# A change to a kernel

A Trainium2 kernel in Tile. Each change is traced through the code before it is run; then its result is given, and at the end why.

## The inputs

From the reference program:

~~~python
D_MODEL = 1024
BATCH = 1
SEQ = 1024
DEPTH = 2
DEC_BATCH = 8
DEC_SEQ = 16
PAST_LEN = 1024
CHUNK = 64
Q_BLOCK = 128
N_EVEN = (DEPTH + 1) // 2
N_ODD = DEPTH // 2
D_A = D_MODEL
D_B = D_MODEL
CONV_W = 31
HB_DK = 128
HB_HEADS = D_B // HB_DK
HB_DV = D_B // HB_HEADS
D_C = 2 * D_MODEL
HC_HEADS = 16
HC_DIM = D_C // HC_HEADS // 2
IN_EVEN = 3 * D_A + 4 * D_B
IN_ODD = 4 * D_C
ALPHA = (2.0 * DEPTH) ** 0.25
BETA = (8.0 * DEPTH) ** -0.25
EPS = 1e-5
kernel_name = "hybrid_stream_conv_hgrn2_diffattn_step"
_drawn_inputs = setup_inputs
def setup_inputs(seed: int = 0) -> dict:
    key = jax.random.key(seed)
    ks = jax.random.split(key, 24)
    nrm = jax.random.normal
    f32 = jnp.float32
    return {
        "x_prompt": nrm(ks[0], (BATCH, SEQ, D_MODEL), f32),
        "x_sample": nrm(ks[1], (DEC_BATCH, DEC_SEQ, D_MODEL), f32),
        "state_conv": 0.5 * nrm(ks[2], (N_EVEN, DEC_BATCH, CONV_W - 1, D_A), f32),
        "state_hgrn": 0.5 * nrm(ks[3], (N_EVEN, DEC_BATCH, HB_HEADS, HB_DK, HB_DV), f32),
        "cache_k": nrm(ks[4], (N_ODD, DEC_BATCH, PAST_LEN, HC_HEADS, 2 * HC_DIM), f32),
        "cache_v": nrm(ks[5], (N_ODD, DEC_BATCH, PAST_LEN, HC_HEADS, 2 * HC_DIM), f32),
        "w_in_even": nrm(ks[6], (N_EVEN, D_MODEL, IN_EVEN), f32) * D_MODEL ** -0.5,
        "w_out_even": nrm(ks[7], (N_EVEN, D_A + D_B, D_MODEL), f32) * (D_A + D_B) ** -0.5 * BETA,
        "conv_w": nrm(ks[8], (N_EVEN, CONV_W, D_A), f32) * CONV_W ** -0.5,
        "conv_b": 0.01 * nrm(ks[9], (N_EVEN, D_A), f32),
        "conv_ln_g": 1.0 + 0.02 * nrm(ks[10], (N_EVEN, D_A), f32),
        "conv_ln_b": 0.02 * nrm(ks[11], (N_EVEN, D_A), f32),
        "hgrn_lb_logits": nrm(ks[12], (N_EVEN, D_B), f32),
        "hgrn_norm_g": 1.0 + 0.02 * nrm(ks[13], (N_EVEN, HB_DV), f32),
        "w_in_odd": nrm(ks[14], (N_ODD, D_MODEL, IN_ODD), f32) * D_MODEL ** -0.5,
        "w_out_odd": nrm(ks[15], (N_ODD, D_C, D_MODEL), f32) * D_C ** -0.5 * BETA,
        "lam_q1": 0.1 * nrm(ks[16], (N_ODD, HC_DIM), f32),
        "lam_k1": 0.1 * nrm(ks[17], (N_ODD, HC_DIM), f32),
        "lam_q2": 0.1 * nrm(ks[18], (N_ODD, HC_DIM), f32),
        "lam_k2": 0.1 * nrm(ks[19], (N_ODD, HC_DIM), f32),
        "subln_g": 1.0 + 0.02 * nrm(ks[20], (N_ODD, 2 * HC_DIM), f32),
        "post_ln_g": 1.0 + 0.02 * nrm(ks[21], (DEPTH, D_MODEL), f32),
        "post_ln_b": 0.02 * nrm(ks[22], (DEPTH, D_MODEL), f32),
    }
def setup_inputs(seed=0):
    import zlib
    import numpy as np
    out = dict(_drawn_inputs(seed))
    spreads = {}
    factors = {'state_hgrn': 8.0,
     'conv_b': 8.0,
     'conv_ln_g': 28.996,
     'conv_ln_b': 25.907,
     'hgrn_norm_g': 23.623,
     'lam_q1': 3.073,
     'lam_q2': 3.058,
     'subln_g': 32.041}
    for name, (base, spread) in spreads.items():
        noise = np.random.default_rng([zlib.crc32(name.encode()), seed]).standard_normal(out[name].shape)
        drawn = base * np.exp(spread * noise) if base else spread * noise
        out[name] = __import__('jax').numpy.asarray(drawn.astype(out[name].dtype))
    for name, factor in factors.items():
        out[name] = (out[name] * factor).astype(out[name].dtype)
    return out
~~~

## The kernel

This version passes the check below. Parts that the changes do not touch are left out, as marked.

~~~python
import math
from contextlib import ExitStack
import concourse.bass as bass
import concourse.tile as tile
from concourse import mybir
from concourse._compat import with_exitstack
F32 = mybir.dt.float32
F32R = mybir.dt.float32r
AF = mybir.ActivationFunctionType
ALU = mybir.AluOpType
AX = mybir.AxisListType
PSUM = bass.MemoryType.PSUM
P = 128
D = 1024
KT = D // P
TP = 1024
NS = 8
SQ = 16
T = TP + NS * SQ
NT = T // P
G = 3
GW = T // G
CONVW = 31
HB = 8
HC = 16
# ... lines 26 to 29 left out
LAM_INIT = 0.8 - 0.6 * math.exp(-0.3 * 1)
NEG = -1.0e30
class Ctx:
    pass
def f32(ap):
    return ap.bitcast(F32)
def split(c, src, hi, lo, lo_eng=None):
    nc = c.nc
    nc.scalar.copy(hi, src)
    (lo_eng or nc.vector).tensor_tensor(lo, src, f32(hi), ALU.subtract)
class WStream:
    def __init__(self, c, raw_bufs=2, split_bufs=2):
        self.c, self.items, self.ahead = c, [], raw_bufs
        c.wraw = c.outer.enter_context(c.tc.tile_pool(name="wraw", bufs=raw_bufs))
        c.wsp = c.outer.enter_context(c.tc.tile_pool(name="wsp", bufs=split_bufs))
        self.raw, self.parts, self.pos = {}, {}, 0
    def add_cols(self, w, col, eng):
        self.items.append((w[:, col : col + P].rearrange("(k p) n -> p k n", p=P), eng))
    def add_rows(self, w, row, eng):
        self.items.append((w[row : row + P, :], eng))
    def add_half(self, w, k, n, eng):
        self.items.append(
            (w[k * P : (k + 2) * P, n * 512 : (n + 1) * 512].rearrange("(b p) e -> p b e", p=P), eng)
        )
    def _load(self, i):
        if i in self.raw or i >= len(self.items) or i < self.pos:
            return
        t = self.c.wraw.tile([P, D], F32, tag="raw", name="w_raw")
        src = self.items[i][0]
        dst = t if len(src.shape) == 2 else t.rearrange("p (k n) -> p k n", k=src.shape[1])
        self.c.nc.sync.dma_start(out=dst, in_=src)
        self.raw[i] = t
    def _split(self, i):
        if i in self.parts or i >= len(self.items):
            return
        self._load(i)
        t = self.raw.pop(i)
        hi = self.c.wsp.tile([P, D], F32R, tag="wh", name="w_hi")
        lo = self.c.wsp.tile([P, D], F32R, tag="wl", name="w_lo")
        split(self.c, t, hi, lo, self.items[i][1])
        self.parts[i] = (hi, lo)
# ... lines 71 to 73 left out
    def get(self):
        i = self.pos
        self._split(i)
        self._load(i + 1)
        self._split(i + 1)
        self.pos = i + 1
        for n in range(i + 2, i + 2 + self.ahead):
# ... lines 81 to 87 stand in the diff
        next(gens[i][0], None)
    for g, _ in gens:
        for _ in g:
            pass
def pri(c, gen, offset):
    while True:
        if offset:
            with c.tc.high_priority(offset):
                r = next(gen, gen)
        else:
            r = next(gen, gen)
# ... lines 99 to 104 stand in the diff
            inst.ins, c.marks[-c.pace].ins.name,
            mybir.DependencyInfo(mybir.DependencyClass.NoSync, mybir.DependencyReason.DATA), reason="pace",
        )
def dense(c, w, g):
    nc = c.nc
    wh, wl = w
    ps = c.pdn.tile([P, GW], F32, tag="dn", name="dn")
    xh, xl = c.xh[g], c.xl[g]
    for k in range(KT):
        kk = slice(k * P, (k + 1) * P)
# ... lines 115 to 118 left out
        nc.tensor.matmul(ps, lhsT=wl[:, kk], rhs=xh[:, k, :], start=False, stop=(k == KT - 1))
    return ps
def transpose_x(c, src, i):
    nc = c.nc
    g, o = divmod(i, G)
    for half in range(2):
        ps = c.ptr.tile([P, 4, P], F32, tag="tr", name="xT_ps")
# ... lines 126 to 132 left out
def alloc_x(c, pool):
    c.xh = [pool.tile([P, KT, GW], F32R, name=f"xh{g}") for g in range(G)]
    c.xl = [pool.tile([P, KT, GW], F32R, name=f"xl{g}") for g in range(G)]
# ... lines 136 to 141 left out
def norm_rows(c, zt):
    nc = c.nc
    st = c.tsm.tile([P, 2, 6], F32, tag="lns", name="bn_st")
    for h in range(2):
        nc.vector.bn_stats(out=st[:, h, :], in_=zt[:, h * 512 : (h + 1) * 512])
    mv = c.tsm.tile([P, 2], F32, tag="lnm", name="bn_mv")
    nc.vector.bn_aggr(out=mv, in_=st)
    r = rstd_of(c, c.tsm, mv[:, 1:2], 1, "lnr")
    nc.vector.scalar_tensor_tensor(zt, zt, mv[:, 0:1], c.lng[:, 0, :], ALU.subtract, ALU.mult)
    nc.vector.scalar_tensor_tensor(zt, zt, r, c.lng[:, 1, :], ALU.mult, ALU.add)
def branch_a(c, j, a):
    nc = c.nc
    u = c.tu.tile([P, 30 + TP + NS * 46], F32, tag="u", name="u")
    c.u[j] = u
    us = u[:, 30 + TP :].rearrange("p (s r) -> p s r", r=46)
# ... lines 157 to 161 left out
    wg = c.ws.get()
    sg = []
    for g in range(G):
        pg = dense(c, wg, g)
        s = c.tg.tile([P, GW], F32, tag="sg", name="sg")
        nc.scalar.activation(s, pg, AF.Sigmoid)
        sg.append(s)
        yield
    ps = c.ptr.tile([P, 2, 120], F32, tag="tr", name="st_ps")
# ... lines 171 to 173 left out
    wa = c.ws.get()
    for g in range(G):
        pa = dense(c, wa, g)
        n = GW if g < 2 else TP - 2 * GW
        nc.vector.tensor_tensor(u[:, 30 + g * GW : 30 + g * GW + n], pa[:, :n], sg[g][:, :n], ALU.mult)
        if g == 2:
            nc.vector.tensor_tensor(
                us[:, :, 30:46],
                pa[:, n:].rearrange("p (s r) -> p s r", r=SQ),
                sg[g][:, n:].rearrange("p (s r) -> p s r", r=SQ),
                ALU.mult,
            )
        yield
def conv_branch(c, j, a):
    nc = c.nc
    u = c.u.pop(j)
    us = u[:, 30 + TP :].rearrange("p (s r) -> p s r", r=46)
    cv = c.tcv.tile([P, T], F32, tag="cv", name="cv")
    cs = cv[:, TP:].rearrange("p (s r) -> p s r", r=SQ)
    for k in range(CONVW):
        wk = c.vec[:, j, k : k + 1]
        if k == 0:
            nc.vector.tensor_scalar(cv[:, :TP], u[:, 0:TP], wk, c.vec[:, j, 31:32], ALU.mult, ALU.add)
            nc.vector.tensor_scalar(cs, us[:, :, 0:SQ], wk, c.vec[:, j, 31:32], ALU.mult, ALU.add)
        else:
            nc.vector.scalar_tensor_tensor(cv[:, :TP], u[:, k : k + TP], wk, cv[:, :TP], ALU.mult, ALU.add)
            nc.vector.scalar_tensor_tensor(cs, us[:, :, k : k + SQ], wk, cs, ALU.mult, ALU.add)
        if k == 3:
            ps = c.ptr.tile([P, 3, P], F32, tag="tr", name="cb_ps")
            cc = c.tst.tile([P, 2, 120], F32, tag="cc", name="cc")
            nc.gpsimd.tensor_copy(cc.rearrange("p b (s r) -> p (b s) r", r=30), us[:, :, 16:46])
            nc.tensor.transpose(out=ps[:30, 2, :], in_=u[:, TP : TP + 30], identity=c.ident)
# ... lines 206 to 226 left out
def branch_b(c, j, a):
# ... lines 228 to 253 left out
    for g in range(G):
        ps = dense(c, w, g)
        vt = c.tg.tile([P, GW], F32, tag="vt", name="vt")
# ... lines 257 to 277 left out
def hgrn_head(c, j, a):
# ... lines 279 to 283 left out
    for g in range(G):
# ... lines 285 to 288 left out
        def level(idx, qq):
            for ch in range(3):
                for b in range(4):
                    t0 = ch * P + 32 * b
# ... lines 293 to 302 left out
        for i in range(7):
            L = 1 << i
            if L <= 16:
                level(i + 1, q)
            elif L == 32:
                for ch in range(prompt):
                    for b in (0, 2):
                        t0 = ch * P + 32 * b
# ... lines 311 to 317 left out
            else:
                for ch in range(prompt):
                    t0 = ch * P
# ... lines 321 to 324 left out
            nb = n // (2 * L)
# ... lines 326 to 372 left out
            po = c.pos.tile([P, P], F32, tag="os", name="o_ps")
# ... lines 374 to 377 left out
            pst = c.pos.tile([P, P], F32, tag="os", name="s_ps")
# ... lines 379 to 387 left out
            po = c.pos.tile([P, P], F32, tag="os", name="os_ps")
# ... lines 389 to 406 left out
                ps = c.pos.tile([P, 2, P], F32, tag="os", name="sn_ps")
# ... lines 408 to 428 left out
        c.late.append(lambda g=g, o=o, z=z: hgrn_out(c, j, g, o, z))
        yield
def hgrn_out(c, j, g, o, z):
    nc = c.nc
    pt = c.ptr.tile([P, 3, P], F32, tag="tr", name="oT_ps")
    for ch in range(3):
        nc.tensor.transpose(out=pt[:, ch, :], in_=o[:, ch, :], identity=c.ident)
    ob = c.to.tile([P, GW], F32, tag="obT", name="obT")
    nc.vector.scalar_tensor_tensor(ob, pt.rearrange("p c t -> p (c t)"), c.hng, z, ALU.mult, ALU.mult)
    nc.gpsimd.dma_start(out=c.m_d[g][D + j * P : D + (j + 1) * P, :], in_=ob)
# ... lines 439 to 442 left out
def channel_stat(c, out, src, func, **kw):
    nc = c.nc
    for g in range(G):
        sl = slice(g * GW, (g + 1) * GW)
        ps = c.pos.tile([P, GW], F32, tag="os", name="stat_ps")
        nc.tensor.matmul(ps, lhsT=c.ones_d, rhs=src[:, sl], start=True, stop=True)
        nc.scalar.activation(out[:, sl], ps, func, **kw)
def conv_norm(c):
# ... lines 451 to 453 left out
    yield
    for j in range(KT):
# ... lines 456 to 464 left out
        yield
# ... lines 466 to 468 left out
    for j in range(KT):
# ... lines 470 to 473 left out
        yield
def branch_a_out(c, j, a):
    nc = c.nc
    w = c.ws.get()
    gj, bj = c.vec[:, j, 32:33], c.vec[:, j, 33:34]
    for g in range(G):
        cn = c.tf.tile([P, GW], F32, tag="f", name="cn")
        nc.sync.dma_start(out=cn, in_=c.conv_d[j][:, g * GW : (g + 1) * GW])
        ps = dense(c, w, g)
        z = c.tz.tile([P, GW], F32, tag="z", name="za")
        silu_psum(c, z, ps)
        s = c.tk.tile([P, GW], F32, tag="k", name="cs")
# ... lines 486 to 490 left out
        yield
def load_m(c, g, k, w=GW):
    m = c.tm.tile([P, GW], F32, tag="m", name="m")
    c.nc.sync.dma_start(out=m[:, :w], in_=c.m_d[g][k * P : (k + 1) * P, :w])
    return m
def split_m(c, m):
    mh = c.tm.tile([P, GW], F32R, tag="mh", name="mh")
    ml = c.tm.tile([P, GW], F32R, tag="ml", name="ml")
    split(c, m, mh, ml)
    return mh, ml
def out_even(c, a):
    nc = c.nc
    order = [(g, k) for g in range(G) for k in EVEN_K]
    ms = {}
    def stage(i):
        if i < len(order) and i not in ms:
            ms[i] = load_m(c, *order[i])
    parts = {}
    stage(0)
    stage(1)
    for i, (g, k) in enumerate(order):
        first, last = k == EVEN_K[0], k == EVEN_K[-1]
        if first:
            acc = [[c.pac.tile([P, 512], F32, tag=f"ac{t}{n}", name="acc") for n in range(2)] for t in range(3)]
        for n in (i, i + 1):
            if n < len(order) and n not in parts:
                stage(n)
                parts[n] = split_m(c, ms.pop(n))
        stage(i + 2)
        mh, ml = parts.pop(i)
        wh, wl = c.ws.get()
        for t in range(3):
            tt = slice(t * P, (t + 1) * P)
            for n in range(2):
                sl = slice(n * 512, (n + 1) * 512)
                ps = acc[t][n]
                nc.tensor.matmul(ps, lhsT=mh[:, tt], rhs=wh[:, sl], start=first, stop=False)
                nc.tensor.matmul(ps, lhsT=mh[:, tt], rhs=wl[:, sl], start=False, stop=False)
                nc.tensor.matmul(ps, lhsT=ml[:, tt], rhs=wh[:, sl], start=False, stop=last)
        if not last:
# ... lines 531 to 537 stand in the diff
                sl = slice(n * 512, (n + 1) * 512)
                nc.vector.scalar_tensor_tensor(zt[:, sl], xr[:, sl], ALPHA, acc[t][n], ALU.mult, ALU.add)
            norm_rows(c, zt)
            nc.sync.dma_start(out=c.x1_d[ti], in_=zt)
            transpose_x(c, zt, ti)
EVEN_K = list(range(KT, 2 * KT)) + list(range(KT))
def even_layer(c, a):
    nc, tc = c.nc, c.tc
    with ExitStack() as es:
        pool = lambda name, bufs, **kw: es.enter_context(tc.tile_pool(name=name, bufs=bufs, reuse_waits="tile", **kw))
        alloc_x(c, pool("xin", 1))
        c.pdn, c.ptr = pool("pdn", 2, space=PSUM), pool("ptr", 2, space=PSUM)
        with tc.tile_pool(name="xld", bufs=3, reuse_waits="tile") as xld:
            xts = []
            for i in range(NT):
                if i == 3:
                    c.ws.prime()
                xt = xld.tile([P, D], F32, tag="xt", name="xt")
                nc.sync.dma_start(out=xt, in_=c.x_rows(i))
                transpose_x(c, xt, i)
        c.plev, c.pos = pool("plev", 1, space=PSUM), pool("pos", 2, space=PSUM)
        cst = pool("cst0", 1)
        c.csum = cst.tile([P, T], F32, name="csum")
        c.vec = cst.tile([P, KT, 36], F32, name="vec")
# ... lines 562 to 573 left out
        nc.gpsimd.memset(c.ones_d, 1.0 / D)
        for t in c.att + c.att_s:
            nc.gpsimd.memset(t, 0.0)
        with tc.tile_pool(name="vr", bufs=1, side="right", reuse_waits="tile") as vp:
            vr = vp.tile([36, D], F32, name="vr")
            nc.sync.dma_start(out=vr[0:31, :], in_=a.conv_w[0])
            for i, v in enumerate((a.conv_b, a.conv_ln_g, a.conv_ln_b, a.hgrn_lb_logits)):
                nc.sync.dma_start(out=vr[31 + i : 32 + i, :], in_=v)
            nc.sync.dma_start(out=vr[35:36, 0:P], in_=a.hgrn_norm_g)
            vps = c.ptr.tile([P, KT, 36], F32, tag="tr", name="vec_ps")
            for j in range(KT):
                n = 36 if j == 0 else 35
                nc.tensor.transpose(out=vps[:, j, :n], in_=vr[:n, j * P : (j + 1) * P], identity=c.ident[:n, :n])
# ... lines 587 to 590 left out
        mx, ex, sm = (cst.tile([P, HB], F32, name=n) for n in ("mx", "ex", "sm"))
# ... lines 592 to 594 left out
        nc.vector.reciprocal(sm, ex)
        nc.vector.tensor_tensor(ex, ex, sm, ALU.mult)
# ... lines 597 to 605 left out
        for j in range(HB):
            weave((branch_b(c, j, a), 12), (pri(c, conv_branch(c, j, a), int(OPT["conv_pri"])), 31), (flusher(c), 4))
            if j + 2 < KT:
                weave((pri(c, hgrn_head(c, j, a), int(OPT["lev_pri"])), HGRN_STEPS), (branch_a(c, j + 2, a), 6))
            elif j == HB - 2:
                run(hgrn_head(c, j, a))
        gates = (x for j in range(KT) for x in branch_a_out(c, j, a))
        weave((pri(c, hgrn_head(c, HB - 1, a), int(OPT["lev_pri"])), HGRN_STEPS), (conv_norm(c), 17))
# ... lines 614 to 616 left out
    alloc_x(c, c.x1T.enter_context(tc.tile_pool(name="x1T", bufs=1, reuse_waits="tile")))
    with ExitStack() as es:
        pool = lambda name, bufs, **kw: es.enter_context(tc.tile_pool(name=name, bufs=bufs, reuse_waits="tile", **kw))
        c.tm, c.tz2, c.tsm = pool("tm", 3), pool("tz2", 2), pool("tsm", 3)
        c.lng = pool("lngp", 1).tile([P, 2, D], F32, name="lng")
        nc.gpsimd.dma_start(out=c.lng[:, 0, :], in_=a.post_ln_g[0].partition_broadcast(P))
        nc.gpsimd.dma_start(out=c.lng[:, 1, :], in_=a.post_ln_b[0].partition_broadcast(P))
        c.pac, c.ptr = pool("pac", 1, space=PSUM), pool("ptr", 2, space=PSUM)
        out_even(c, a)
def run(g):
    for _ in g:
        pass
def head_of(c, h):
    return c.heads.setdefault(h, Ctx())
def odd_keys(c, h, a):
    nc = c.nc
    hd = head_of(c, h)
    hd.ks = ks = [c.tqk.tile([P, TP], F32R, tag="ks", name="ks") for _ in range(2)]
    hd.kl = kl = c.tqk2.tile([P, TP], F32R, tag="kl", name="kl")
    w = c.ws.get()
    for g in range(G):
        ps = dense(c, w, g)
        n = GW if g < 2 else TP - 2 * GW
        sl = slice(g * GW, g * GW + n)
# ... lines 641 to 653 left out
        nb = 3 if g < 2 else 2
# ... lines 655 to 660 left out
def odd_values(c, h, a):
# ... lines 662 to 665 left out
    for g in range(G):
        ps = dense(c, w, g)
        vt = c.tst.tile([P, GW], F32, tag="kt", name="vt")
# ... lines 669 to 677 left out
def odd_queries(c, h, a):
# ... lines 679 to 682 left out
    for g in range(G):
        ps = dense(c, w, g)
        n = GW if g < 2 else TP - 2 * GW
        sl = slice(g * GW, g * GW + n)
# ... lines 687 to 697 left out
def odd_order():
    if OPT["ord"] == "qkv":
        first = [("q", 0), ("k", 0), ("v", 0), ("q", 1)]
        steps = [[("k", h + 1), ("v", h + 1), ("q", h + 2)] for h in range(HC)]
    elif OPT["ord"] == "kqv":
        first = [("k", 0), ("q", 0), ("v", 0), ("k", 1)]
        steps = [[("q", h + 1), ("v", h + 1), ("k", h + 2)] for h in range(HC)]
    else:
        first = [("k", 0), ("v", 0), ("q", 0)]
        steps = [[("k", h + 1), ("v", h + 1), ("q", h + 1)] for h in range(HC)]
    return first, [[x for x in s if x[1] < HC] for s in steps]
# ... lines 709 to 713 left out
def prompt_attention(c, h, a):
# ... lines 715 to 720 left out
    def scores(qb):
# ... lines 722 to 726 left out
        both = c.psc.tile([P, 2, 512], F32, tag="sc", name="sc") if nh == 1 and OPT["both"] else None
        for m in range(2):
            r = slice(64 * m, 64 * m + 64)
            if nh == 1 and OPT["small"]:
                sc = c.ptr.tile([P, 512], F32, tag="tr", name="sc1").unsqueeze(1)
            else:
                sc = c.psc.tile([P, 2, 512], F32, tag="sc", name="sc") if both is None else both[:, m : m + 1, :]
# ... lines 734 to 742 left out
            if both is None:
                nc.vector.memset(sc[0:64, nh - 1, w - 64 : w], NEG)
                nc.vector.tensor_reduce(nm[:, m : m + 1], sc[:, :nh, :w], AX.XY, ALU.max, negate=True)
            elif m == 1:
                nc.vector.memset(both[0:64, :, w - 64 : w], NEG)
                nc.vector.tensor_reduce(nm, both[:, :, :w], AX.X, ALU.max, negate=True)
            ps.append(sc)
        for m in range(2):
            p = c.tp.tile([P, TP], F32, tag="p", name="p")
# ... lines 752 to 756 left out
        cc = c.tsm.tile([P, 1], F32, tag="cc", name="cc")
# ... lines 758 to 762 left out
    acc = {}
    def turn(qb, k0, p):
        kn = min(4, qb + 1 - k0)
        pt = c.ptr.tile([P, 4, P], F32, tag="tr", name="pT_ps")
        for b in range(kn):
            nc.tensor.transpose(out=pt[:, b, :], in_=p[:, (k0 + b) * P : (k0 + b + 1) * P], identity=c.ident)
        pts = c.tpt.tile([P, 4, P], F32, tag="pt", name="pt")
        (nc.scalar.copy if k0 == 0 else nc.vector.tensor_copy)(pts[:, :kn, :], pt[:, :kn, :])
        return lambda: values(qb, k0, kn, pts)
    def values(qb, k0, kn, pts):
        if k0 == 0:
            acc[qb] = c.ppv.tile([P, P], F32, tag="pv", name="pv")
        po = acc[qb]
        for b in range(kn):
            nc.tensor.matmul(po, lhsT=pts[:, b, :], rhs=v[:, k0 + b, :], start=(k0 + b == 0), stop=(k0 + b == qb))
        if k0 + kn == qb + 1:
            acc.pop(qb)
            nc.scalar.copy(ob[:, qb, :], po)
            sq = c.to.tile([P, P], F32, tag="sq", name="sq")
            nc.scalar.activation(sq, ob[:, qb, :], AF.Square, accum_out=ss[:, qb : qb + 1])
    la = int(OPT["la"])
    ready, due = {}, []
    for qb in range(TP // P + la):
        if qb < TP // P:
            ready[qb] = scores(qb)
            yield
        if qb == 3:
            flush(c)
        if qb >= la:
            p = ready.pop(qb - la)
            for k0 in range(0, qb - la + 1, 4):
                due.append(turn(qb - la, k0, p))
                if len(due) > int(OPT["lag"]):
                    due.pop(0)()
                yield
    for f in due:
        f()
    rl = c.tsm.tile([P, 8], F32, tag="rl", name="rl")
# ... lines 801 to 806 left out
    nc.gpsimd.tensor_tensor(ob, ob, ss.unsqueeze(2).broadcast_to([P, 8, P]), ALU.mult)
    c.late.append(lambda: attention_out(c, h, ob))
    yield
def attention_out(c, h, ob):
    nc = c.nc
    for half in range(2):
        pt = c.ptr.tile([P, 4, P], F32, tag="tr", name="oT_ps")
# ... lines 814 to 818 left out
def odd_gate(c, h, a):
    nc = c.nc
    w = c.ws.get()
    for g in range(G):
        n = GW if g < 2 else TP - 2 * GW
        o = c.tg.tile([P, GW], F32, tag="o", name="o")
        nc.sync.dma_start(out=o[:, :n], in_=c.o_d[h][:, g * GW : g * GW + n])
        ps = dense(c, w, g)
        s = c.tg.tile([P, GW], F32, tag="sg", name="sg")
# ... lines 828 to 834 stand in the diff
class Decode:
    N = 4 * NS
    def __init__(self, c, a, pool):
        self.c, self.a = c, a
        nc = c.nc
        self.qbd = pool("qbd", 1).tile([P, 4, NS, 4, SQ], F32, name="qbd")
# ... lines 841 to 850 stand in the diff
        kn = self.dg.tile([P, 4, NS * SQ], F32, tag="kn", name="kn")
        qt = self.dg.tile([P, 4, NS * SQ], F32, tag="qt", name="qt")
        for h in range(4):
            r = slice(32 * h, 32 * h + 32)
            nc.sync.dma_start(out=kn[r, :, :], in_=c.ks_d[4 * q + h].rearrange("(b p) t -> p b t", p=32))
            nc.sync.dma_start(out=qt[r, :, :], in_=c.qs_d[4 * q + h].rearrange("(b p) t -> p b t", p=32))
        self.ops[q] = kn, qt
    def spread(self, q):
        qt = self.ops[q][1]
        for h in range(4):
            r = slice(32 * h, 32 * h + 32)
            self.c.nc.gpsimd.tensor_copy(self.qbd[r, :, :, h, :], qt[r, :, :].rearrange("p b (s t) -> p b s t", t=SQ))
    def load_k(self, upto):
        while self.nk < min(upto, 2 * self.N):
# ... lines 865 to 874 left out
    def load_v(self, upto):
        while self.nv < min(upto, 2 * self.N):
            n, half = divmod(self.nv, 2)
            q, s = divmod(n, NS)
            nc = self.c.nc
            vt = self.dv.tile([P, 4, 512], F32, tag="v", name="dv")
            nc.sync.dma_start(
                out=vt,
                in_=self.a.cache_v[0, s, half * 512 : (half + 1) * 512, 4 * q : 4 * q + 4, :].rearrange("(b k) h e -> k b (h e)", k=P),
            )
            self.vr[n, half] = vt
            if half:
                vn = self.vn[n] = self.dvn.tile([SQ, 512], F32, tag="vn", name="vn")
                nc.sync.dma_start(out=vn, in_=self.c.vs_d[q][s * SQ : (s + 1) * SQ, :])
            self.nv += 1
    def scores(self, n, half):
        nc = self.c.nc
        q, s = divmod(n, NS)
        if half == 0:
            self.sc = self.psc.tile([P, 2, 512], F32, tag="sc", name="sc")
        kr = self.kr.pop((n, half))
# ... lines 896 to 906 left out
    def softmax(self, n):
# ... lines 908 to 910 left out
        sn = self.psm.tile([P, SQ], F32, tag="sm", name="sn")
        for b in range(2):
            for m in range(2):
                nc.tensor.matmul(
                    sn[64 * m : 64 * m + 64, :],
                    lhsT=self.qbd[:, 2 * m + b, s].rearrange("p h t -> p (h t)"),
                    rhs=kn[:, 2 * m + b, s * SQ : (s + 1) * SQ], start=(b == 0), stop=(b == 1),
                )
        nm = self.dsm.tile([P, 2], F32, tag="nm", name="dnm")
# ... lines 920 to 922 left out
        p = self.dp.tile([P, PAST + SQ], F32, tag="p", name="dp")
        l = self.dsm.tile([P, 2], F32, tag="l", name="dl")
        nc.scalar.activation(
            p[:, :PAST].rearrange("p (i n) -> p i n", i=2), self.sc, AF.Exp, bias=nm[:, 0:1], accum_out=l[:, 0:1]
        )
        nc.scalar.activation(p[:, PAST:], sn, AF.Exp, bias=nm[:, 0:1], accum_out=l[:, 1:2])
        nc.vector.tensor_tensor(l[:, 0:1], l[:, 0:1], l[:, 1:2], ALU.add)
        nc.vector.reciprocal(l[:, 0:1], l[:, 0:1])
# ... lines 931 to 945 stand in the diff
                out=pt[:kp, b, :], in_=p[:, (k0 + b) * P : (k0 + b) * P + kp], identity=self.c.ident
            )
        pts = self.dpt.tile([P, 4, 4, 2, SQ], F32, tag="pt", name="dpt")
# ... lines 949 to 962 stand in the diff
        c, nc = self.c, self.c.nc
        e = n % 2
        pr = self.psm.tile([P, P], F32, tag="sm", name="pr")
        nc.tensor.matmul(pr[64 * e : 64 * e + 64, :], lhsT=c.sel, rhs=self.pvs, start=True, stop=True)
        if e == 0:
            self.o = self.do.tile([P, P], F32, tag="o", name="do")
        o = self.o
        nc.scalar.copy(o[64 * e : 64 * e + 64, :], pr[64 * e : 64 * e + 64, :])
        if e == 0:
            return
        sq = self.do.tile([P, P], F32, tag="sq", name="dsq")
        ss = self.dsm.tile([P, 1], F32, tag="ss", name="dss")
        nc.scalar.activation(sq, o, AF.Square, accum_out=ss)
        nc.vector.tensor_scalar(ss, ss, 1.0 / P, EPS, ALU.mult, ALU.add)
        nc.gpsimd.tensor_tensor(ss, ss, c.mhalf[:, :1], ALU.pow)
        nc.vector.tensor_scalar(o, o, ss, None, ALU.mult)
    def store(self, n):
        c, nc = self.c, self.c.nc
        q, s = divmod(n, NS)
        if s % 2 == 0:
            return
        pt = self.ptr.tile([P, 2, 4, SQ], F32, tag="tr", name="doT_ps")
        nc.tensor.transpose(out=pt.rearrange("p s h t -> p (s h t)"), in_=self.o, identity=c.ident)
# ... lines 986 to 994 stand in the diff
        self.spread(0)
        self.load_k(3)
        self.load_v(2)
        for half in range(2):
            self.scores(0, half)
            self.load_k(4 + half)
        self.softmax(0)
        self.load_v(3)
        yield
        for n in range(self.N):
            nxt = n + 1 < self.N
            q = (n + 1) // NS
            if nxt and (n + 1) % NS == 0:
                self.spread(q)
            if nxt and (n + 2) % NS == 0 and n + 2 < self.N:
                self.group((n + 2) // NS)
            if nxt:
# ... lines 1012 to 1093 stand in the diff
    nc, tc = c.nc, c.tc
    cst = c.outer.enter_context(tc.tile_pool(name="cst1", bufs=1, side="right", reuse_waits="tile"))
    lq = cst.tile([P, 4, 64], F32, name="lq")
    for i, v in enumerate((a.lam_q1, a.lam_k1, a.lam_q2, a.lam_k2)):
        nc.gpsimd.dma_start(out=lq[:, i, :], in_=v[0].partition_broadcast(P))
    lp = cst.tile([P, 2, 64], F32, name="lp")
# ... lines 1100 to 1114 left out
    nc.sync.dma_start(out=c.sel, in_=a.const[:, 512:576])
    def pools(es):
        return lambda name, bufs, **kw: es.enter_context(tc.tile_pool(name=name, bufs=bufs, reuse_waits="tile", **kw))
    c.heads = {}
    with ExitStack() as es:
        pool = pools(es)
# ... lines 1121 to 1137 stand in the diff
        run(chain(proj[p](c, h, a) for p, h in first))
        for h in range(HC):
            n = 3 * len(steps[h])
            weave(
                (pri(c, prompt_attention(c, h, a), int(OPT["att_pri"])), ATT_STEPS),
                (chain([proj[p](c, i, a) for p, i in steps[h]]), n),
            )
        flush(c)
    c.pace = 0
    dec = Decode(
        c, a, lambda name, bufs, **kw: c.outer.enter_context(
            tc.tile_pool(name=name, bufs=bufs, side="right", reuse_waits="tile", **kw)
        )
    )
    it = pri(c, dec.steps(), int(OPT["dec_pri"]))
    def some(n):
        for _ in range(n):
            next(it, None)
            yield
    with ExitStack() as es:
        pool = pools(es)
# ... lines 1159 to 1174 stand in the diff
        c.pac = pool("pac", 1, space=PSUM)
        oo = out_odd(c, a)
        def first(n):
# ... lines 1178 to 1185 stand in the diff
    m = np.zeros((P, 640), np.float32)
    m[:, 0:128] = np.eye(P)
    s = np.arange(P)[:, None] % 32
    t = np.arange(32)[None, :]
    for lev in range(LEVELS):
        if lev == 0:
            ok = s == t
        else:
            L = 1 << (lev - 1)
# ... lines 1195 to 1204 left out
_INS = [
    "x_prompt", "x_sample", "state_conv", "state_hgrn", "cache_k", "cache_v", "w_in_even", "w_out_even",
    "conv_w", "conv_b", "conv_ln_g", "conv_ln_b", "hgrn_lb_logits", "hgrn_norm_g", "w_in_odd", "w_out_odd",
    "lam_q1", "lam_k1", "lam_q2", "lam_k2", "subln_g", "post_ln_g", "post_ln_b",
]
_OUTS = [
    ("y_prompt", (1, TP, D)), ("y_sample", (NS, SQ, D)), ("conv_prompt", (1, 1, CONVW - 1, D)),
    ("hgrn_prompt", (1, 1, HB, P, P)), ("k_prompt", (1, 1, TP, HC, P)), ("v_prompt", (1, 1, TP, HC, P)),
    ("conv_sample", (1, NS, CONVW - 1, D)), ("hgrn_sample", (1, NS, HB, P, P)),
    ("k_sample", (1, NS, SQ, HC, P)), ("v_sample", (1, NS, SQ, HC, P)),
]
@with_exitstack
def tile_trunk(ctx: ExitStack, tc: tile.TileContext, ap: dict):
# ... lines 1218 to 1223 left out
    a.w_in_odd, a.w_out_odd = ap["w_in_odd"][0], ap["w_out_odd"][0]
    xs = ap["x_sample"].rearrange("s t d -> (s t) d")
    c.x_rows = lambda i: ap["x_prompt"][0, i * P : (i + 1) * P, :] if i < TP // P else xs
    c.conv_d = [tc.dram_tile([P, T], F32, name=f"conv_d{j}") for j in range(KT)]
    c.x1_d = [tc.dram_tile([P, D], F32, name=f"x1_d{i}") for i in range(NT)]
    cp = ctx.enter_context(tc.tile_pool(name="const", bufs=1))
# ... lines 1230 to 1232 left out
    nc.gpsimd.memset(c.mhalf, -0.5)
    c.eps = cp.tile([P, 1], F32, name="eps")
    nc.gpsimd.memset(c.eps, EPS)
    dt = lambda name, shape: tc.dram_tile(shape, F32, name=name)
    c.ks_d = [dt(f"ks_d{h}", [P, P]) for h in range(HC)]
    c.qs_d = [dt(f"qs_d{h}", [P, P]) for h in range(HC)]
# ... lines 1239 to 1246 stand in the diff
        ws.add_cols(a.w_in_even, j * P, nc.gpsimd)
    for j in range(HB):
        for part in (4, 3, 5, 6):
            ws.add_cols(a.w_in_even, part * D + j * P, nc.gpsimd)
        if j + 2 < KT:
            ws.add_cols(a.w_in_even, D + (j + 2) * P, nc.gpsimd)
            ws.add_cols(a.w_in_even, (j + 2) * P, nc.gpsimd)
    for j in range(KT):
        ws.add_cols(a.w_in_even, 2 * D + j * P, nc.gpsimd)
    for g in range(G):
        for k in EVEN_K:
            ws.add_rows(a.w_out_even, k * P, nc.vector)
    first, steps = odd_order()
    for part, h in first + [x for s in steps for x in s]:
# ... lines 1261 to 1270 stand in the diff
    odd_layer(c, a)
def kernel(**inputs):
    import numpy as np
    import concourse.bacc as bacc
    from concourse.bass_utils import run_bass_kernel_spmd
    nc = bacc.Bacc("TRN2", target_bir_lowering=False, num_devices=1)
# ... lines 1277 to 1279 left out
    for name, x in host.items():
        arrays[f"in_{name}"] = x
        ap[name] = nc.dram_tensor(f"in_{name}", x.shape, mybir.dt.from_np(x.dtype), kind="ExternalInput").ap()
    for name, shape in _OUTS:
        ap[name] = nc.dram_tensor(f"out_{name}", shape, F32, kind="ExternalOutput").ap()
# ... lines 1285 to 1287 left out
    return tuple(res[f"out_{name}"] for name, _ in _OUTS)
~~~

## The check

Each version is built for the chip and then run in the instruction-level simulator with its race detector on. The run must end, and the outputs must be finite and agree with the reference within bounds. A version can fail by a data race, a semaphore race, a deadlock, NaN or inf, wrong values, a read of memory that it has not written, or a refusal by the build. The simulator fills memory that was never written with NaN and refuses most reads of bytes that still belong to an earlier tile. Tile gives a tile its slot at its first write; tiles of one tag take their slots in the order in which the code first writes them, while other ready work may be reordered; a deadlock over slots is found when the kernel is built. The race detector takes semaphore waits and drains, with what follows from them, as order. Queue order serves between TensorE's matmuls and transposes, except in the row-tile case below; on another engine it does not order a compute instruction's write after an earlier compute instruction's read, whatever the distance. It also counts as data races, when nothing orders them, two engines on one PSUM bank and 32-partition quadrant, reads included; two matmuls from different row tiles of one tiling mode into one bank and quadrant; and two Pool instructions in which different Q7 cores both read or both write the same 16 partitions, the cores being counted from each operand's start partition. A wait on an engine's compute instruction covers its earlier compute instructions. Most reads of SBUF or PSUM bytes last written under another tensor's name are refused, padding included.

## Change 1, to the kernel above

~~~diff
--- before.py
+++ after.py
@@ -81,7 +81,7 @@
             if len(self.raw) < self.ahead:
                 self._load(n)
         return self.parts.pop(i)
-OPT = dict(lag=2, small=0, mix=1, pace=0, ord="qkv", qsb=6, la=1, tp=6, tpt=4, att_pri=0, lev_pri=500, dec_pri=0, conv_pri=0, both=0)
+OPT = dict(dpt=3, tmh=17, dec2=16, odd_k=5, lag=2, small=0, mix=1, pace=0, ord="qkv", qsb=6, la=1, tp=6, tpt=4, att_pri=0, lev_pri=500, dec_pri=0, conv_pri=0, both=0)
 def weave(*gens):
     events = sorted(((k + 0.5) / n, i) for i, (_, n) in enumerate(gens) for k in range(n))
     for _, i in events:
@@ -99,6 +99,16 @@
         if r is gen:
             return
         yield
+class Banks:
+    def __init__(self, pool):
+        self.pool = pool
+    def tile(self, shape, dt, tag=None, name=None):
+        t = self.pool.tile([P, 512], dt, tag="bank", name=name)[:, : math.prod(shape[1:])]
+        if len(shape) == 3:
+            return t.rearrange("p (a b) -> p a b", a=shape[1])
+        if len(shape) == 4:
+            return t.rearrange("p (a b c) -> p a b c", a=shape[1], b=shape[2])
+        return t
 def hold_back(c, inst):
     if c.pace and len(c.marks) >= c.pace:
         c.tc.add_manual_dep(
@@ -531,7 +541,7 @@
             continue
         for t in range(3):
             ti = 3 * g + t
-            zt = c.tz2.tile([P, D], F32, tag="zt", name="zt")
+            zt = c.tz2.tile([P, D], F32, tag="zt", name="zt", bufs=3)
             xr = c.tz2.tile([P, D], F32, tag="xr", name="xr")
             nc.sync.dma_start(out=xr, in_=c.x_rows(ti))
             for n in range(2):
@@ -828,7 +838,7 @@
         nc.scalar.activation(s, ps, AF.Tanh, scale=0.5)
         nc.vector.scalar_tensor_tensor(s, s, 1.0, ps, ALU.add, ALU.mult)
         if g == 2:
-            nc.gpsimd.dma_start(out=c.zs_d[h], in_=s[:, n:])
+            nc.gpsimd.dma_start(out=c.zs_d[h // 4][:, h % 4, :], in_=s[:, n:])
         nc.vector.tensor_tensor(o[:, :n], o[:, :n], s[:, :n], ALU.mult)
         nc.gpsimd.dma_start(out=c.m_d[g][h * P : (h + 1) * P, :n], in_=o[:, :n])
         yield
@@ -841,10 +851,11 @@
         nc.gpsimd.memset(self.qbd.rearrange("p b s h t -> p (b s h t)"), 0.0)
         self.dg, self.dk, self.dkt, self.dv = pool("dg", 1), pool("dk", 3), pool("dkt", 2), pool("dv", 3)
         self.dvn = pool("dvn", 2)
-        self.dp, self.dpt, self.do, self.dsm = pool("dp", 2), pool("dpt", 2), pool("do", 1), pool("dsm", 2)
-        self.psc, self.psm = pool("psc2", 1, space=PSUM), pool("psm", 2, space=PSUM)
-        self.ptr = pool("ptr2", 1, space=PSUM)
+        self.dp, self.dpt, self.do, self.dsm = pool("dp", 2), pool("dpt", int(OPT["dpt"])), pool("do", 1), pool("dsm", 2)
+        self.psc = pool("psc2", 1, space=PSUM)
+        self.psm = self.ptr = Banks(pool("dmix", 3, space=PSUM))
         self.kr, self.vr, self.p, self.ops, self.pv, self.vn = {}, {}, {}, {}, {}, {}
+        self.due = []
         self.nk = self.nv = 0
     def group(self, q):
         c, nc = self.c, self.c.nc
@@ -931,15 +942,11 @@
         nc.vector.tensor_tensor(l[:, 0:1], l[:, 0:1], c.coef, ALU.mult)
         nc.vector.tensor_scalar(p, p, l[:, 0:1], None, ALU.mult)
         self.p[n] = p
-    def values(self, n, part):
+    def turn(self, n, part):
         nc = self.c.nc
-        p = self.p[n]
-        if part == 0:
-            self.pv[n] = self.psm.tile([P, P], F32, tag="sm", name="dpv")
-        pv = self.pv[n]
+        p = self.p[n] if part < 2 else self.p.pop(n)
         k0 = 4 * part
         nb, kp = (4, P) if part < 2 else (1, SQ)
-        vt = self.vr.pop((n, part)) if part < 2 else self.vn.pop(n).unsqueeze(1)
         pt = self.ptr.tile([P, 4, P], F32, tag="tr", name="dpT_ps")
         for b in range(nb):
             nc.tensor.transpose(
@@ -949,14 +956,25 @@
         for m in range(2):
             src = pt[:kp, :nb, 64 * m : 64 * m + 64].rearrange("p b (h t) -> p b h t", t=SQ)
             (nc.vector.tensor_copy if m else nc.scalar.copy)(pts[:kp, :nb, :, m, :], src)
+        self.due.append(lambda: self.values(n, part, pts))
+    def pay(self):
+        self.due.pop(0)()
+    def values(self, n, part, pts):
+        nc = self.c.nc
+        if part == 0:
+            self.pv[n] = self.psm.tile([P, P], F32, tag="sm", name="dpv")
+        pv = self.pv[n]
+        nb, kp = (4, P) if part < 2 else (1, SQ)
+        vt = self.vr.pop((n, part)) if part < 2 else self.vn.pop(n).unsqueeze(1)
         for b in range(nb):
             for h in range(4):
                 nc.tensor.matmul(
                     pv[32 * h : 32 * h + 32, :], lhsT=pts[:kp, b, h].rearrange("p m t -> p (m t)"),
-                    rhs=vt[:kp, b, h * P : (h + 1) * P], start=(k0 + b == 0), stop=(part == 2),
+                    rhs=vt[:kp, b, h * P : (h + 1) * P], start=(part == 0 and b == 0), stop=(part == 2),
                 )
-        if part == 2:
-            self.p.pop(n)
+        if part < 2:
+            self.load_v(2 * n + 4 + part)
+        else:
             self.pvs = self.do.tile([P, P], F32, tag="pvs", name="pvs")
             nc.scalar.copy(self.pvs, self.pv.pop(n))
     def join(self, n):
@@ -986,9 +1004,7 @@
         os = self.do.tile([P, 4, 2, SQ], F32, tag="os", name="os")
         nc.scalar.mul(os, pt.rearrange("p s h t -> p h s t"), c.subg)
         t0 = (s - 1) * SQ
-        nc.gpsimd.dma_start(
-            out=c.os_d[q].rearrange("h p t -> p h t")[:, :, t0 : t0 + 2 * SQ], in_=os.rearrange("p h s t -> p h (s t)")
-        )
+        nc.gpsimd.dma_start(out=c.os_d[q][:, :, t0 : t0 + 2 * SQ], in_=os.rearrange("p h s t -> p h (s t)"))
     STEPS = 6
     def steps(self):
         self.group(0)
@@ -1012,82 +1028,98 @@
                 self.scores(n + 1, 0)
                 self.load_k(2 * n + 6)
             yield
-            self.values(n, 0)
-            self.load_v(2 * n + 4)
+            self.turn(n, 0)
             if n:
-                self.join(n - 1)
+                self.pay()
             yield
             if nxt:
                 self.scores(n + 1, 1)
                 self.load_k(2 * n + 7)
             yield
-            self.values(n, 1)
-            self.load_v(2 * n + 5)
+            self.turn(n, 1)
+            self.pay()
+            if n:
+                self.join(n - 1)
             yield
             if nxt:
                 self.softmax(n + 1)
+            yield
+            self.turn(n, 2)
+            self.pay()
             if n:
                 self.store(n - 1)
             yield
-            self.values(n, 2)
-            yield
+        self.pay()
         self.join(n)
         self.store(n)
         yield
+def odd_passes():
+    p = [(g, n, [3 * g, 3 * g + 1, 3 * g + 2][: 3 if g < 2 else 2 + n]) for g in range(G) for n in range(2)]
+    return p + [(2, 0, [8])]
+OUT_STEPS = 7 * KT
 def out_odd(c, a):
     nc = c.nc
-    order = [(g, n, k) for g in range(G) for n in range(2) for k in range(2 * KT)]
-    ms, parts = {}, {}
-    def stage(i):
-        if i < len(order) and i not in ms:
-            g, n, k = order[i]
-            if g == 2:
-                c.before_last_group()
-            w = GW if g < 2 else TP - 2 * GW
-            m = ms[i] = load_m(c, g, k, w)
-            if g == 2:
-                os = c.tm.tile([P, P], F32, tag="os", name="os")
-                zs = c.tm.tile([P, P], F32, tag="zs", name="zs")
-                nc.sync.dma_start(out=os, in_=c.os_d[k // 4][k % 4])
-                nc.sync.dma_start(out=zs, in_=c.zs_d[k])
-                nc.gpsimd.tensor_tensor(m[:, w:], os, zs, ALU.mult)
-    def prep(i):
-        if i < len(order) and i not in parts:
-            stage(i)
-            parts[i] = split_m(c, ms.pop(i))
-    for i, (g, n, k) in enumerate(order):
+    order = [(*p, k) for p in odd_passes() for k in range(2 * KT)]
+    ms, parts, zts = {}, {}, {}
+    def load(g, k):
+        if (g, k) in ms or (g, k) in parts:
+            return
+        ms[g, k] = load_m(c, g, k, GW if g < 2 else TP - 2 * GW)
+    def prep(g, k):
+        if (g, k) in parts:
+            return
+        load(g, k)
+        m = ms.pop((g, k))
+        w = GW if g < 2 else TP - 2 * GW
+        mh = c.tmh.tile([P, GW], F32R, tag="mh", name="mh")
+        ml = c.tmh.tile([P, GW], F32R, tag="ml", name="ml")
+        split(c, m[:, :w], mh[:, :w], ml[:, :w])
+        parts[g, k] = mh, ml
+    def prep_streams(q):
+        os = c.tm.tile([P, 4, P], F32, tag="os", name="os_in", bufs=1)
+        zs = c.tm.tile([P, 4, P], F32, tag="zs", name="zs_in", bufs=1)
+        nc.sync.dma_start(out=os, in_=c.os_d[q])
+        nc.sync.dma_start(out=zs, in_=c.zs_d[q])
+        nc.vector.tensor_tensor(os, os, zs, ALU.mult)
+        for i in range(4):
+            mh, ml = parts[2, 4 * q + i]
+            split(c, os[:, i, :], mh[:, 2 * P :], ml[:, 2 * P :])
+    for i, (g, n, tiles, k) in enumerate(order):
         sl = slice(n * 512, (n + 1) * 512)
         if k == 0:
-            acc = [c.pac.tile([P, 512], F32, tag=f"ac{t}", name="acc") for t in range(3)]
-            if n == 0:
-                zts = [c.tz2.tile([P, D], F32, tag=f"zt{t}", name="zt") for t in range(3)]
-        last_group = g == 2 and i + 2 >= len(order)
+            acc = {t: c.pac.tile([P, 512], F32, tag=f"ac{t % 3}", name="acc") for t in tiles}
+            for t in tiles:
+                if t not in zts:
+                    zts[t] = c.tz2.tile([P, D], F32, tag=f"zt{t % 3}", name="zt")
         for x in (i, i + 1):
-            if order[min(x, len(order) - 1)][0] < 2 or g == 2:
-                prep(x)
-        if i + 2 < len(order) and (order[i + 2][0] < 2 or g == 2):
-            stage(i + 2)
+            if x < len(order):
+                prep(order[x][0], order[x][3])
+        if i + 2 < len(order):
+            load(order[i + 2][0], order[i + 2][3])
+        if g == 2 and 8 in tiles and n == 1 and k % 4 == 0:
+            prep_streams(k // 4)
         if k % 2 == 0:
             wh2, wl2 = c.ws.get()
         wh, wl = (x[:, (k % 2) * 512 : (k % 2 + 1) * 512] for x in (wh2, wl2))
-        mh, ml = parts.pop(i)
-        for t in range(3):
-            tt = slice(t * P, (t + 1) * P)
+        mh, ml = parts[g, k]
+        if (n == 1 and g < 2) or tiles == [8]:
+            parts.pop((g, k))
+        for t in tiles:
+            tt = slice((t % 3) * P, (t % 3 + 1) * P)
             ps = acc[t]
             nc.tensor.matmul(ps, lhsT=mh[:, tt], rhs=wh, start=(k == 0), stop=False)
             nc.tensor.matmul(ps, lhsT=mh[:, tt], rhs=wl, start=False, stop=False)
             nc.tensor.matmul(ps, lhsT=ml[:, tt], rhs=wh, start=False, stop=(k == 2 * KT - 1))
         if k == 2 * KT - 1:
-            for t in range(3):
-                ti = 3 * g + t
+            for t in tiles:
                 zt = zts[t]
                 xr = c.tz2.tile([P, 512], F32, tag="xr", name="xr")
-                nc.sync.dma_start(out=xr, in_=c.x1_d[ti][:, sl])
+                nc.sync.dma_start(out=xr, in_=c.x1_d[t][:, sl])
                 nc.vector.scalar_tensor_tensor(zt[:, sl], xr, ALPHA, acc[t], ALU.mult, ALU.add)
-                if n == 1:
-                    norm_rows(c, zt)
-                    out = a.y_prompt[0, ti * P : (ti + 1) * P, :] if ti < 8 else a.y_sample.rearrange("s t d -> (s t) d")
-                    nc.gpsimd.dma_start(out=out, in_=zt)
+                if (n == 1 and t < 8) or tiles == [8]:
+                    norm_rows(c, zts.pop(t))
+                    out = a.y_prompt[0, t * P : (t + 1) * P, :] if t < 8 else a.y_sample.rearrange("s t d -> (s t) d")
+                    nc.sync.dma_start(out=out, in_=zt)
         if k % 2:
             yield
 def odd_layer(c, a):
@@ -1121,17 +1153,7 @@
         c.tqk, c.tqk2, c.tv, c.tst = pool("tqk", 4), pool("tqk2", 2), pool("tv", 2), pool("tst", 2)
         c.tp, c.tpt, c.to, c.tsm = pool("tp", int(OPT["tp"])), pool("tpt", int(OPT["tpt"])), pool("to", 1), pool("tsm", 2)
         c.psc = pool("psc", 2, space=PSUM)
-        if OPT["mix"]:
-            mix = pool("mix", 4, space=PSUM)
-            class Mix:
-                def tile(self, shape, dt, tag=None, name=None):
-                    n = math.prod(shape[1:])
-                    t = mix.tile([P, 512], dt, tag="mix", name=name)[:, :n]
-                    return t.rearrange("p (a b) -> p a b", a=shape[1]) if len(shape) == 3 else t
-            c.pdn = c.ptr = c.ppv = Mix()
-        else:
-            c.pdn = pool("pdn", 2, space=PSUM)
-            c.ptr, c.ppv = pool("ptr", 1, space=PSUM), pool("ppv", 1, space=PSUM)
+        c.pdn = c.ptr = c.ppv = Banks(pool("mix", 4, space=PSUM))
         c.pace = int(OPT["pace"])
         proj = {"q": odd_queries, "k": odd_keys, "v": odd_values}
         first, steps = odd_order()
@@ -1159,16 +1181,12 @@
         c.tg = pool("tg", 3)
         c.pdn = pool("pdn", 2, space=PSUM)
         gates = (x for h in range(HC) for x in odd_gate(c, h, a))
-        n = 16 * dec.STEPS
+        n = int(OPT["dec2"]) * dec.STEPS
         weave((gates, 3 * HC), (some(n), n))
     c.x1T.close()
-    def before_last_group():
-        for _ in it:
-            pass
-    c.before_last_group = before_last_group
     with ExitStack() as es:
         pool = pools(es)
-        c.tm, c.tz2, c.tsm = pool("tm", 3), pool("tz2", 1), pool("tsm", 2)
+        c.tm, c.tmh, c.tz2, c.tsm = pool("tm", 3), pool("tmh", int(OPT["tmh"])), pool("tz2", 1), pool("tsm", 2)
         c.lng = pool("lngp", 1).tile([P, 2, D], F32, name="lng")
         nc.gpsimd.dma_start(out=c.lng[:, 0, :], in_=a.post_ln_g[1].partition_broadcast(P))
         nc.gpsimd.dma_start(out=c.lng[:, 1, :], in_=a.post_ln_b[1].partition_broadcast(P))
@@ -1178,8 +1196,9 @@
             for _ in range(n):
                 next(oo)
                 yield
-        n = 16 * dec.STEPS
-        weave((first(31), 31), (some(n), n))
+        n = (dec.N - int(OPT["dec2"])) * dec.STEPS + 1
+        with_dec = 5 * KT + int(OPT["odd_k"])
+        weave((first(with_dec), with_dec), (some(n), n))
         run(oo)
 def consts_np():
     import numpy as np
@@ -1239,8 +1258,8 @@
     c.vs_d = [dt(f"vs_d{q}", [P, 512]) for q in range(4)]
     c.o_d = [dt(f"o_d{h}", [P, TP]) for h in range(HC)]
     c.m_d = [dt(f"m_d{g}", [2 * D, GW]) for g in range(G)]
-    c.zs_d = [dt(f"zs_d{h}", [P, P]) for h in range(HC)]
-    c.os_d = [dt(f"os_d{q}", [4, P, P]) for q in range(4)]
+    c.zs_d = [dt(f"zs_d{q}", [P, 4, P]) for q in range(4)]
+    c.os_d = [dt(f"os_d{q}", [P, 4, P]) for q in range(4)]
     ws = c.ws = WStream(c)
     for j in range(2):
         ws.add_cols(a.w_in_even, D + j * P, nc.gpsimd)
@@ -1261,10 +1280,9 @@
         ws.add_cols(a.w_in_odd, {"q": 0, "k": 2 * D, "v": 4 * D}[part] + h * P, nc.vector)
     for h in range(HC):
         ws.add_cols(a.w_in_odd, 6 * D + h * P, nc.vector)
-    for g in range(G):
-        for n in range(2):
-            for k in range(0, 2 * KT, 2):
-                ws.add_half(a.w_out_odd, k, n, nc.vector)
+    for _, n, _ in odd_passes():
+        for k in range(0, 2 * KT, 2):
+            ws.add_half(a.w_out_odd, k, n, nc.vector)
     c.k_eng = nc.vector
     c.pace, c.marks = 0, []
     even_layer(c, a)
~~~

### Trace

1. The hunks, in order.
   - OPT gains `dpt`, `tmh`, `dec2`, `odd_k`.
   - New class `Banks` gives 512-column PSUM tiles under one tag, `bank`.
   - The even layer's `zt` gets `bufs=3`.
   - `zs_d` and `os_d` become four DRAM tiles of [P,4,P].
   - Decode's `psm` and `ptr` share 3 banks. `values` is split into `turn` (transpose, copy) and a deferred `values`, run by `pay`.
   - The steps of `steps()` are reordered.
   - `out_odd` runs seven passes, keeps `parts[g,k]`, and adds `prep_streams`.
   - `Mix` becomes `Banks`. `before_last_group` is removed. The second weave gets new counts. Weights are queued by `odd_passes`.

2. PSUM banks. In the last phase `psc2` holds [P,2,512], which is 2 banks, `dmix` 3, and `pac` 3 (tags ac0, ac1, ac2). That is 8 of 8. With the gates it is 2 + 3 + 2 = 7. Decode's shapes through `Banks` are [P,16], [P,128], [P,4,128] and [P,2,4,16]; the products 16, 128, 512 and 128 all fit 512 columns.

3. Can the 3 shared banks lock up? The first writes in trip n run pt(n,0); pt(n,1); pv(n); pr(n-1); sn(n+1); pt(n,2); doT. Only pv(n) lives long, from `values(n,0)` to the copy into `pvs` in trip n+1. Every other tile is read soon after its write by instructions that need no later bank. With one bank held, two remain free, and slots come from a free pool, so pt(n,2) gets one. No cycle.

4. Decode's SBUF slots. `due` holds at most two closures, against 3 `dpt` slots. For `dv`, `values(n,0)` pops load 2n and then loads index 2n+3, leaving 2n+1, 2n+2, 2n+3: three of 3. `vn[n+1]` is loaded there too, after `values(n-1,2)` popped vn[n-1] in step 2 of the same trip: two of 2. `dp`: p[n+1] is made before `turn(n,2)` pops p[n], two of 2. `pvs(n-1)` is written in step 2 of trip n and read by `join(n-1)` in step 4. All hold.

5. `turn(n,2)` transposes 16 columns into pt[:16,0,:], and `values` reads `pts[:16,0]` with vn of 16 rows. The start flag is `part == 0 and b == 0`, the same condition as k0+b == 0. Each 32-partition block of pv starts once and then accumulates on TensorE. No change in meaning.

6. The passes: (0,0), (0,1), (1,0), (1,1) with three tiles each, (2,0,[6,7]), (2,1,[6,7,8]), (2,0,[8]). Weights: 7 × 8 = 56 `add_half` items, against 56 `get` calls at even k. The n columns agree.

7. `parts` life. First trip: prep (0,0), (0,1), load (0,2). By the end of pass (0,0) 16 pairs live. At (0,1) k=0 the pair (0,0) is popped. At (0,1) k=15, (1,0) is prepared with one old pair alive, and 17 slots suffice. In group 2 nothing is popped before the [8] pass, so 16 live. There, `prep` and `load` of later k return early because the key is still in `parts`. Good.

8. Columns of `mh` and `ml`. For g=2, w = 1024-768 = 256, so `split` fills 0:256. Tiles 6 and 7 read 0:256. Tile 8 reads 256:384, filled by `prep_streams(k // 4)` at k=0,4,8,12 of pass (2,1) before the matmuls of those k. The [8] pass rereads them. `zts[8]` gets columns 512:1024 at (2,1), then 0:512, then `norm_rows`. Complete.

9. Space. In the last phase the pools are tmh 17·2·1536 = 52224, m 4608, os+zs 4096, zt+xr 14336, lng 8192: 83456 B plus small statistics. The gate phase had x1T 73728 + tg 9216 = 82944 B. So the phases are nearly level, and `dpt` adds 2048 B to both. The full total depends on key tiles in left-out lines, so it cannot be formed; nothing printed shows an overflow.

10. Who writes `zs_d[q]`? `odd_gate` writes `[:, h % 4, :]` from 128 columns for h=0..15, all before the last phase. Whole.

11. Who writes `os_d[q]`? `store(n)` acts at odd s, writing columns (s-1)·16 to +32: s=1 gives 0:32, 3 gives 32:64, 5 gives 64:96, 7 gives 96:128. The last range of q=3 comes only from `store(31)`, in the tail after the loop: `self.pay()`, `self.join(n)`, `self.store(n)`, `yield`.

12. Is that tail reached? Yields of `steps()`: one before the loop, then six per trip (scores 0; turn 0; scores 1; turn 1; softmax; turn 2), 6·32 = 192, making 193, then the tail's own yield, number 194. One `next(it)` runs to one yield, as `pri` yields once per `next(gen, gen)`. Running the tail needs call 194.

13. Calls made. The gate phase has n = 16·6 = 96. The last phase has n = (32-16)·6 + 1 = 97. The sum is 193. Does the drain in `weave` push further? It runs `for _ in g` over `some(n)`, whose body is `for _ in range(n)`, so it stops at n calls. The removed `before_last_group` did `for _ in it: pass`, which exhausted the iterator. After the weave only `run(oo)` follows. Call 193 ends at the last yield of trip 31: `turn(31,2)` is queued, `values(31,1)` paid, and `store(30)` returns at once since s=6 is even. The tail never issues.

14. Are the other groups ready when read? oo step 40 falls at 40.5/45 = 0.9, after 87 of the 97 decode calls, so 183 calls in all, inside trip 30. `store(23)` ran in trip 24, so os_d[0..2] are written before the reads at steps 40, 42, 44. `prep_streams(3)` runs at step 46, after the weave.

15. The consequence. `prep_streams(3)` loads all of `os_d[3]`, whose columns 96:128 for four heads have no writer. The simulator holds NaN there. By the code the DMA brings those bytes to `os`, VectorE multiplies them by `zs`, `split` puts the product in mh/ml columns 352:384, and matmuls carry it into rows 96..127 of tile 8. By the code those rows go through `norm_rows` to `y_sample`, samples 6 and 7.

16. Weighing. Banks, slots, weights and column coverage close. The missing 194th call is certain on every schedule. The cause is an unwritten DRAM region, and the stated behaviour for such bytes is a NaN fill, not a refusal, so the expected sign is NaN on the way to `y_sample`. A report as an unwritten read is the near alternative.

Verdict before the run: it produces NaN or inf (chance of passing: 4 in 100).

### Result

The version produced NaN or inf.

~~~text
NonfiniteError: os_d3_145 has 16384 nan elements, 25%
~~~

## Trying a fix

Steps 11 to 15 found it: `store(31)` needs call 194 and 193 are made. In `os_d3_145`, columns 96:128 of four heads on 128 partitions are 16384 of 65536 elements, the 25% named. The last weave has to supply one more call.

~~~diff
--- before.py
+++ after.py
@@ -1197,5 +1197,5 @@
                 next(oo)
                 yield
-        n = (dec.N - int(OPT["dec2"])) * dec.STEPS + 1
+        n = (dec.N - int(OPT["dec2"])) * dec.STEPS + 2
         with_dec = 5 * KT + int(OPT["odd_k"])
         weave((first(with_dec), with_dec), (some(n), n))
~~~

The calls become 96 + 98 = 194, so the tail's `pay`, `join(31)` and `store(31)` are issued inside the weave, before `run(oo)` reaches `prep_streams(3)`. No bank or byte of space is added. The earlier reads keep their order: by oo step 45 `os_d[2]` is long written. The remaining risk is a fault behind the NaN in the last passes for tile 8, whose columns and slots close on paper. Chance of passing: 90 in 100.

The patched version passed the check.

The run confirms that with 98 calls in the last weave the outputs are finite and within bounds; the patched version was not run on a chip. The patch cures the fault: it issues the missing tail and adds no wait or order between existing instructions. Nothing of the change is given up. Draining `it` after the last `weave` and before `run(oo)` would also serve, by the code. No run tested any hunk of the change alone.

## Why change 1 failed

The deciding rule is generator arithmetic in the code: a body after the last yield reached issues no instruction, and `some(n)` makes n calls and no more, even when `weave` drains it. The NaN fill is the simulator's stated behaviour. Before the change `before_last_group` protected the tail: its `for _ in it: pass` exhausted the iterator, whatever the counts of the weaves.

By the code a chip would be harmed too (not run): `prep_streams(3)` would read whatever bytes DRAM held, and samples 6 and 7 of `y_sample` would be computed from them.

The trace in hindsight. The forecast before the first run was right. The counts of steps 11 to 13 decided it and hold. One wording in step 13 is off: at call 193 `turn(31, 2)` has already run, and what stays queued is its `values(31, 2)`, which the tail's `self.pay()` would run. Step 15 followed the gap to `y_sample` by the code; the message names only `os_d3_145`.

Recounted and holding: 7 passes × 8 = 56 weight items, 83456 and 82944 bytes in step 9, and 183 calls in step 14. Step 9 left the full SBUF total open because of left-out lines. The patched version, which differs from the failing one only in `+ 2`, passed, which settles that along with the bank and slot doubts of steps 2 to 4. The message also settles step 16's alternative: NaN was reported, not a refused read.

To carry over. When a change reshapes a generator that is driven by counted `next` calls, or removes the loop that drained it, count its yields including the tail's and compare them with the calls made, then find which writes lie after the last yield reached.
